# Transformer layer: gated linear attention, strided attention, gated feed-forward, final norm

A Trainium2 kernel in Tile, and a series of changes to it. Each change is traced through the code, then its result is given.

The kernel keeps 512 prompt columns and 32 sample columns side by side in `[128, T]` tiles, with `T` = 544 worked in two halves of `NH` = 272. Weights stream in by DMA; `w_split` cuts each chunk into a rounded part `hi` and a remainder `lo`, and `mm_k` sums three matmuls per product in PSUM. Side work runs as generators in three lanes, advanced one step by each `pump`. After the mixers, `mid` adds the residual, `ffn` runs 22 pairs of up tiles and eight down tiles, and a last normalisation divides by the root mean square, which comes from a ones matmul, `Ln` and `Exp`. Slots are given at a tile's first write, and the semaphores follow from the recorded reads and writes of each tile.

## The inputs

The reference program's inputs, by name, type and shape:

~~~text
x_prompt: float32 [1, 512, 1024]
x_sample: float32 [8, 4, 1024]
state_gla: float32 [1, 8, 4, 128, 256]
cache_kv_w128: float32 [1, 8, 128, 2, 4, 64]
cache_kv_w512: float32 [1, 8, 512, 2, 4, 64]
cache_kv_w2048: float32 [1, 8, 1024, 2, 4, 64]
c_prompt: float32 [1, 1024]
c_sample: float32 [8, 1024]
norm1_g: float32 [1, 1024]
norm2_g: float32 [1, 1024]
w_ada: float32 [1, 1024, 6144]
b_ada: float32 [1, 6144]
w_in: float32 [1, 1024, 7440]
b_in: float32 [1, 7440]
w_alpha2: float32 [1, 16, 512]
b_alpha2: float32 [1, 512]
gla_norm_g: float32 [1, 256]
w_proj_a: float32 [1, 1024, 1024]
w_proj_b: float32 [1, 256, 1024]
w_out: float32 [1, 1024, 1024]
w_up: float32 [1, 1024, 5632]
w_down: float32 [1, 2816, 1024]
normf_g: float32 [1024]
~~~

## The kernel

This version passes the check below. Parts that the changes do not touch are left out, as marked.

~~~python
from contextlib import ExitStack
import numpy as np
import concourse.bass as bass
from concourse import mybir
F32 = mybir.dt.float32
F32R = mybir.dt.float32r
AF = mybir.ActivationFunctionType
ALU = mybir.AluOpType
AX = mybir.AxisListType
PSUM = bass.MemoryType.PSUM
D = 1024
NP = 512
NB = 8
NS = 4
T = NP + NB * NS
NH = T // 2
KD = D // 128
DFF = 2816
KF = DFF // 128
PAST = 1024
EPS = 1e-6
OFF = dict(gq=0, gk=512, gv=1024, gr=2048, glr=3072, dq=3088, dk=3856, dv=4624, ga=5392, gb=6416)
NEG = -1.0e30
FT = {}
# ... lines 25 to 27 left out
NFT = len(FT)
CA = {}
# ... lines 30 to 35 left out
NA = _o
CB = ["cos", "sin", "wal4", "glrw", "bvs", "glam", "m12", "pm0", "pm1", "bvg0", "bvg1", "bvd0", "bvd1"]
NRAW = 2112
GB_ORDER = [("gb", m) for m in range(6)] + [("pb", 0), ("pb", 1), ("gb", 6), ("pb", 2), ("pb", 3), ("gb", 7)]
GB_ORDER += [("pb", m) for m in range(4, 8)]
def up_order():
    seq = []
    for m in range(KF):
        seq += [("u1", m), ("u2", m)]
    return seq
def _tables():
# ... lines 47 to 49 left out
    pos = np.concatenate([np.arange(NP, dtype=f), np.tile(PAST + np.arange(NS, dtype=f), NB)])
# ... lines 51 to 55 left out
def prep(inp):
    f = np.float32
    inp = {k: np.asarray(v) for k, v in inp.items()}
    W = inp["w_in"][0]
    A = {}
    x = np.concatenate([inp["x_prompt"][0], inp["x_sample"].reshape(NB * NS, D)], 0)
    A["xT"] = np.ascontiguousarray(x.T.reshape(KD, 128, T))
    def slab(w):
        k, n = w.shape
        return w.reshape(k // 128, 128, n).transpose(1, 0, 2).reshape(128, -1)
    def ft(n, i):
        return W[:, OFF[n] + 128 * i: OFF[n] + 128 * (i + 1)]
# ... lines 68 to 101 left out
    def adap(c0, c1):
        pcs.append(slab(np.concatenate([wa[:, c0:c0 + 128], wa[:, c1:c1 + 128]], 1)))
# ... lines 104 to 113 left out
    def put(n, v):
        a, b = CA[n]
        ca[:v.shape[0], a:b] = v.reshape(v.shape[0], -1)
# ... lines 117 to 151 left out
    put("gms", np.tile(gms, (4, 1)))
# ... lines 153 to 170 left out
    def putb(n, v, c0=0):
        i = CB.index(n)
        cb[i, :v.shape[0], c0:c0 + v.shape[1]] = v
# ... lines 174 to 208 left out
    def kT(cache):
        k = cache[0][:, :, 0]
        r = k.shape[1]
        return k.reshape(NB, r, 2, 2, 64).transpose(3, 4, 0, 2, 1).reshape(128, NB, 2, r)
    def vv(cache):
        return cache[0][:, :, 1].reshape(NB, -1, 256)
# ... lines 215 to 230 left out
OUTS = {
# ... lines 232 to 244 left out
    def kp(a):
        n = a.shape[2]
        return a.reshape(4, 64, n).transpose(2, 0, 1)
    def vp(a):
        return a.reshape(NP, 4, 64)
# ... lines 250 to 253 left out
    def kb(a):
        r = a.shape[-1]
        return a.reshape(2, 64, NB, 2, r).transpose(2, 4, 3, 0, 1).reshape(NB, r, 4, 64)
# ... lines 257 to 264 left out
    v2 = o["vn2"].reshape(4, 64, 2, 4, 256).transpose(0, 2, 1, 3, 4).reshape(NB, 64, 4, 4, 64)
    rest = o["rest"].reshape(NB, 64, 12, 2, 4, 64)
    used = np.stack([k2[:, :64], v2], 3)
    old = np.concatenate([used, rest], 2).reshape(NB, 1024, 2, 4, 64)
    new = np.stack([k2[:, 64], vnew[2]], 2)
    kv2 = np.concatenate([old, new], 1)[None]
    return (yp, ys, sp, kvp[0], kvp[1], kvp[2], ss, kv0, kv1, kv2)
class Body:
    def __init__(self, tc, I, O):
        self.tc, self.nc, self.I, self.O = tc, tc.nc, I, O
        self.lanes = [[], [], []]
        self.late = []
        self.nid = 0
    def t2(self, name="t", dt=F32, pool=None):
        self.nid += 1
        return (pool or self.heap).tile([128, T], dt, tag="t2", name="%s_%d" % (name, self.nid))
    def kv(self, name="kv"):
        self.nid += 1
        return self.kvp.tile([128, NRAW], F32, tag="kv", name="%s_%d" % (name, self.nid))
    def mm(self):
        self.nid += 1
        return self.pmm.tile([128, 2, 512], F32, tag="mm", name="mm_%d" % self.nid)
    def sd(self):
        self.nid += 1
        return self.psd.tile([128, 512], F32, tag="sd", name="sd_%d" % self.nid)
    def c(self, n):
        a, b = CA[n]
        return self.ca[:, a:b]
    def bias(self, n, i):
        j = CA["bft"][0] + FT[(n, i)]
        return self.ca[:, j:j + 1]
    def nbias(self, n, i):
        j = FT[(n, i)]
        return self.nb[:, j:j + 1]
    def cbt(self, n, w=T):
        t = self.t2(n)
        self.nc.sync.dma_start(t[:, :w], self.I["cb"][CB.index(n)][:, :w])
        return t
    def tick(self, n=1):
        for _ in range(n):
            self.pump()
    def pump(self, lanes=None):
        for l in lanes or range(len(self.lanes)):
            q = self.lanes[l]
            while q:
                try:
                    next(q[0])
                    break
                except StopIteration:
                    q.pop(0)
        late, self.late = self.late, []
        for n, fn in late:
            if n <= 0:
                fn()
            else:
                self.late.append((n - 1, fn))
    def drain(self, l):
        while self.lanes[l]:
            self.pump((l,))
    def later(self, fn, n=1):
        self.late.append((n, fn))
    def store(self, dst, src, n=1):
        self.later(lambda: self.nc.sync.dma_start(dst, src), n)
    def act_set(self, i):
        nc = self.nc
        nc.scalar.add_instruction(mybir.InstLoadActFuncSet(name=nc.get_next_instruction_name(), act_func_set_id=i,
                                                           ins=[], outs=[]))
    def w_init(self):
        self.raw = {}
        self.chunks = {}
        self.npiece = 0
        self.nchunk = 0
        self.pos = 0
        self.total = self.I["wst"].shape[0]
    def w_dma(self, upto):
        while self.npiece < min(upto, self.total):
            self.nid += 1
            t = self.rawp.tile([128, 2048], F32, tag="raw", name="raw_%d" % self.npiece)
            self.nc.sync.dma_start(t, self.I["wst"][self.npiece])
            self.raw[self.npiece] = t
            self.npiece += 1
    def w_split(self, upto):
        while self.nchunk <= min(upto, 2 * self.total - 1):
            c = self.nchunk
            p = c // 2
            self.w_dma(p + 1)
            src = self.raw[p][:, (c % 2) * 1024:(c % 2 + 1) * 1024]
            hi = self.hip.tile([128, 1024], F32R, tag="hi", name="hi_%d" % c)
            lo = self.hip.tile([128, 1024], F32R, tag="lo", name="lo_%d" % c)
            self.nc.scalar.copy(hi, src)
            self.nc.vector.tensor_sub(lo, src, hi)
            self.chunks[c] = (hi, lo)
            self.chunks.pop(c - 4, None)
            self.nchunk += 1
            if c % 2 == 1:
                self.raw.pop(p - 3, None)
                self.w_dma(p + 3)
    def w_heap(self, n):
        assert self.pos % 8 == 0
        assert self.nchunk * 8 <= self.pos + 8
        out = []
        b = self.pos
        self.pos += n
        while b < self.pos:
            w = min(4, self.pos - b)
            c, o = divmod(b, 8)
            if c in self.chunks:
# ... lines 372 to 380 left out
            if b % 16 == 0:
                self.w_dma(b // 16 + 2)
        self.nchunk = max(self.nchunk, -(-self.pos // 8))
        return out
    def w_get(self, n):
        b = self.pos
        self.pos += n
        c, o = divmod(b, 8)
        assert (b + n - 1) // 8 == c
        self.w_split(c + 1)
        hi, lo = self.chunks[c]
        return hi[:, o * 128:(o + n) * 128], lo[:, o * 128:(o + n) * 128]
    @staticmethod
    def halves(ps):
        return [ps[:, 0, :NH], ps[:, 1, :NH]]
    def mm_k(self, outs, w, x, first, last):
        wh, wl = w
        xh, xl = x
        nc = self.nc
        for h in range(2):
            nc.tensor.matmul(outs[h], lhsT=wh, rhs=xh[:, h * NH:(h + 1) * NH], start=first, stop=False)
        for h in range(2):
            nc.tensor.matmul(outs[h], lhsT=wh, rhs=xl[:, h * NH:(h + 1) * NH], start=False, stop=False)
        for h in range(2):
            nc.tensor.matmul(outs[h], lhsT=wl, rhs=xh[:, h * NH:(h + 1) * NH], start=False, stop=last)
    def fm_tile(self, X, ws=None):
        ps = self.mm()
        outs = self.halves(ps)
        n = len(X)
        for k in range(n):
            self.mm_k(outs, ws[k] if ws else self.w_get(1), X[k], k == 0, k == n - 1)
        return ps
    @staticmethod
    def two(t):
        return t[:, :].rearrange("p (h n) -> p h n", h=2)
    def split(self, src, name, pool=None):
        hi = self.t2(name + "h", F32R, pool)
        lo = self.t2(name + "l", F32R, pool)
        self.nc.scalar.copy(hi, src)
        self.nc.vector.tensor_sub(lo, src, hi)
        return hi, lo
    def ada_load(self, p):
        t = self.kv("ada")
        self.nc.sync.dma_start(t[:, :2048], self.I["wada"][p])
        return t
    def ada_mm(self, w, psum):
# ... lines 427 to 433 left out
        sb = self.sm.tile([128, 256], F32, tag="adasb", name="adasb_%d" % self.bump(), bufs=2)
        nc.scalar.copy(sb, pa[:, :256])
        return sb, pa
    def ada_sum(self, t):
        sb, pa = t
        nc = self.nc
        sel = self.c("sel")
        nc.tensor.matmul(pa[:, 256:265], lhsT=sb[:, 0:128], rhs=sel, start=True, stop=True)
        nc.tensor.matmul(pa[:, 272:281], lhsT=sb[:, 128:256], rhs=sel, start=True, stop=True)
        return pa[:, 256:288]
    def ada_shift_scale(self, po, A, B, ng, ish, isc, t):
        nc = self.nc
        ba, b1 = self.c("bada"), self.b1
        nc.vector.tensor_scalar(B[:, t, :], po[:, 0:9], ba[:, 8 * ish + t:8 * ish + t + 1], None, op0=ALU.add)
        nc.vector.tensor_scalar(A[:, t, :], po[:, 16:25], b1[:, 8 * isc + t:8 * isc + t + 1], ng[:, t:t + 1],
                                op0=ALU.add, op1=ALU.mult)
    def ada_gate(self, po, G, ig, t):
        nc = self.nc
        ba = self.c("bada")
        for e in range(2):
            i = 8 * ig + t + e
            nc.vector.tensor_scalar(G[:, t + e, :], po[:, 16 * e:16 * e + 9], ba[:, i:i + 1], None, op0=ALU.add)
# ... lines 456 to 475 left out
    def bc(self, v):
        return v.unsqueeze(2).to_broadcast([128, 8, 4])
    def modulate(self, dst, src, A, B, t, c0=0, c1=T):
        nc = self.nc
        e = min(c1, NP)
        nc.scalar.activation(dst[:, c0:e], src[:, c0:e], AF.Identity, bias=B[:, t, 0:1], scale=A[:, t, 0:1])
        if c1 == T:
            s3 = src[:, NP:T].rearrange("p (b s) -> p b s", s=4)
            d3 = dst[:, NP:T].rearrange("p (b s) -> p b s", s=4)
            nc.vector.tensor_mul(d3, s3, self.bc(A[:, t, 1:9]))
            nc.vector.tensor_add(d3, d3, self.bc(B[:, t, 1:9]))
    def rstd(self, psh, scale, eps):
        nc = self.nc
        r = self.t2("rstd")
        for h in range(2):
            nc.scalar.activation(r[:, h * NH:(h + 1) * NH], psh[h], AF.Ln, bias=eps, scale=scale)
        nc.scalar.activation(r, r, AF.Exp, scale=-0.5)
        return r
    def run(self):
        nc, tc, I, O = self.nc, self.tc, self.I, self.O
        with ExitStack() as es:
            P = lambda **k: es.enter_context(tc.tile_pool(**k))
# ... lines 498 to 503 left out
            with ExitStack() as em:
                Q = lambda **k: em.enter_context(tc.tile_pool(**k))
# ... lines 506 to 514 left out
    def startup(self):
        nc, I = self.nc, self.I
        self.w_init()
        self.ca = self.cp.tile([128, NA], F32, name="ca")
# ... lines 519 to 523 left out
        def load(k):
            if k % 5 < 2:
                ada[k] = self.kv("ada")
            else:
                ada[k] = self.rawp.tile([128, 2048], F32, tag="raw", name="ada_%d" % self.bump())
            nc.sync.dma_start(ada[k][:, :2048], I["wada"][k])
            ws[k] = self.t2("ws")
            nc.sync.dma_start(ws[k][:, :384], I["ws"][k])
        for k in range(5):
            load(k)
        self.ones = self.cp.tile([128, 128], F32, name="ones")
        nc.vector.memset(self.ones, 1.0)
        self.eps = self.cp.tile([128, 2], F32, name="eps")
        nc.vector.memset(self.eps[:, 0:1], EPS)
        nc.vector.memset(self.eps[:, 1:2], EPS * 128.0)
        self.b1 = self.cp.tile([128, 48], F32, name="b1")
        nc.vector.tensor_scalar_add(self.b1, self.c("bada"), 1.0)
        self.csil = self.cp.tile([128, 256], F32, name="csil")
# ... lines 542 to 547 left out
        mk = lambda n: self.cp.tile([128, 8, 9], F32, name=n)
        self.A2, self.B2, self.G1, self.G2 = mk("A2"), mk("B2"), mk("G1"), mk("G2")
        A, B = mk("A1"), mk("B1")
        self.hs = self.cp.tile([128, KD, 32], F32, name="hs")
        self.dec = self.cp.tile([128, 4, 8], F32, name="dec")
        self.fac = self.cp.tile([128, 4, 3, 8], F32, name="fac")
        nc.gpsimd.memset(self.fac, 1.0)
        self.h = []
        with self.tc.tile_pool(name="pstart", bufs=1, space=PSUM) as pp:
            acc = lambda: pp.tile([128, 2, 512], F32, tag="acc", bufs=3, name="acc_%d" % self.bump())
            s1 = lambda: pp.tile([128, 512], F32, tag="s1", bufs=2, name="s1_%d" % self.bump())
# ... lines 559 to 561 left out
            def warm(n):
                for _ in range(n):
                    nc.tensor.matmul(pw[:, 0, :128], lhsT=self.ones, rhs=self.ones, start=True, stop=True)
# ... lines 565 to 576 left out
            def early(k):
                (nc.gpsimd if k % 3 == 2 else nc.vector).tensor_mul(x[k], x[k], r)
                wk = ws.pop(k)
                wh, wl = self.t2("wsh", F32R), self.t2("wsl", F32R)
                nc.scalar.copy(wh[:, :384], wk[:, :384])
                nc.gpsimd.tensor_sub(wl[:, :384], wk[:, :384], wh[:, :384])
                wsp[k] = (wh, wl)
            def prep(k, t):
                self.ada_shift_scale(self.ada_sum(t), A, B, self.c("n1g"), 0, 1, k)
                self.modulate(x[k], x[k], A, B, k)
                self.h.append(self.split(x[k], "h"))
                nc.gpsimd.tensor_copy(self.hs[:, k, :], x[k][:, NP:T])
# ... lines 589 to 628 left out
    def bump(self):
        self.nid += 1
        return self.nid
    def evac_bias(self, ps, n, i):
        t = self.t2(n)
        self.nc.scalar.activation(self.two(t), ps[:, :, :NH], AF.Identity, bias=self.bias(n, i))
        return t
# ... lines 636 to 684 left out
    def gla_head(self, hd):
# ... lines 686 to 712 left out
        S = {}
# ... lines 714 to 716 left out
        for j in range(4):
            nc.tensor.matmul(us[j // 2][:, o(j)], lhsT=klt[:, 128 * j:128 * j + 128], rhs=v(j), start=True, stop=True)
        for j in range(4):
            u, t = us[j // 2][:, o(j)], st[j // 2][:, o(j)]
# ... lines 721 to 728 left out
        for half in range(2):
            ps = self.sd()
            hs = slice(128 * half, 128 * half + 128)
            for j in range(4):
                c = slice(128 * j, 128 * j + 128)
                nc.tensor.matmul(ps[:, c], lhsT=v(j)[:, hs], rhs=att[:, c], start=True, stop=(j == 0))
                if j:
                    nc.tensor.matmul(ps[:, c], lhsT=S[j][:, hs], rhs=qp[:, c], start=False, stop=True)
            self.o[2 * hd + half] = self.t2("o")
            nc.scalar.copy(self.o[2 * hd + half][:, :NP], ps)
        self.qg[hd] = None
        yield
    def s0_load(self, i):
        t = self.kv("s0")
        self.nc.sync.dma_start(t[:, :2048], self.I["s0"][i])
        return t
    def gla_sample(self):
# ... lines 746 to 750 left out
        for i in range(4):
            cur = nxt
            nxt = self.s0_load(i + 1) if i < 3 else None
            for bb in range(2):
                b = 2 * i + bb
                for hd in range(4):
                    nc.tensor.matmul(acc[32 * hd:32 * hd + 32, :256], lhsT=self.qgbd[:, hd, b, :],
                                     rhs=cur[:, (bb * 4 + hd) * 256:(bb * 4 + hd + 1) * 256], start=(b == 0), stop=False)
            yield
        for hd in range(4):
            r = slice(32 * hd, 32 * hd + 32)
            nc.tensor.matmul(acc[r, :256], lhsT=self.ats[r, :], rhs=self.vs[r, :], start=False, stop=True)
        ot = self.sm.tile([128, 256], F32, tag="osT", name="osT", bufs=1)
        nc.scalar.copy(ot, acc[:, :256])
# ... lines 765 to 775 left out
    def gla_state(self):
        nc = self.nc
        def load(n):
            hd, half = divmod(n, 2)
            ts = []
            for i in (2 * half, 2 * half + 1):
                t = self.t2("s0")
                src = self.I["s0"][i].rearrange("p (b h v) -> p b h v", b=2, h=4)[:, :, hd, :]
                nc.sync.dma_start(t[:, :512].rearrange("p (b v) -> p b v", b=2), src)
                ts.append(t)
            return ts
# ... lines 787 to 806 left out
        def masked(n):
            hd, half = divmod(n, 2)
            km = self.t2("klm", F32R)
            nc.gpsimd.tensor_mul(km[0:96, :512].rearrange("p (b k) -> p b k", b=4),
                                 ks[0:96, 128 * hd:128 * hd + 128].unsqueeze(1).to_broadcast([96, 4, 128]),
                                 mb[0:96, 4 * half:4 * half + 4].unsqueeze(2).to_broadcast([96, 4, 128]))
            return km
        km = masked(0)
        yield
        for n in range(8):
# ... lines 817 to 820 left out
            for i in range(2):
                u = self.sd()
                for bb in range(2):
                    nc.tensor.matmul(u[:, 256 * bb:256 * bb + 256], lhsT=kc[0:96, 256 * i + 128 * bb:256 * i + 128 * bb + 128],
                                     rhs=vs[hd // 2][0:96, 256 * (hd % 2):256 * (hd % 2) + 256], start=True, stop=True)
                for bb in range(2):
                    b = 4 * half + 2 * i + bb
# ... lines 828 to 831 left out
                self.store(dst, cur[i][:, :512].rearrange("p (b v) -> p b v", b=2), 0)
            yield
    def v_sample_k(self, pa, k, b, n):
        j = k % 4
        raw = self.raw[b // 16][:, (b % 16) * 128:(b % 16) * 128 + n]
        self.nc.tensor.matmul(pa[32 * j:32 * j + 32, :n], lhsT=self.hs[:, k, :], rhs=raw, start=(k < 4), stop=(k >= 4))
    def gv_slice(self, n):
        nc = self.nc
        bv = self.cbt("bvg%d" % n, 512)
        pa = self.sd()
        ps = [self.mm(), self.mm()]
        for k in range(KD):
            if k in (2, 4, 6):
                self.pump()
            wh, wl = self.w_get(4)
            self.v_sample_k(pa, k, self.pos - 4, 512)
            for tt in range(4):
                out = ps[tt // 2][:, tt % 2, :]
                xh, xl = (t[:, 128 * tt:128 * tt + 128] for t in self.h[k])
                nc.tensor.matmul(out, lhsT=xh, rhs=wh, start=(k == 0), stop=False)
                nc.tensor.matmul(out, lhsT=xh, rhs=wl, start=False, stop=False)
                nc.tensor.matmul(out, lhsT=xl, rhs=wh, start=False, stop=(k == KD - 1))
        for tt in range(4):
            t = self.t2("v")
            nc.vector.tensor_add(t[:, :512], ps[tt // 2][:, tt % 2, :], bv[:, :512])
            self.v[n].append(t)
        sb = self.t2("vsp")
        nc.scalar.copy(sb[:, :512], pa)
        self.pump()
        q = self.sd()
        for e in range(2):
            hd = 2 * n + e
            r = slice(32 * hd, 32 * hd + 32)
            nc.tensor.matmul(q[r, :256], lhsT=self.c("sel32"), rhs=sb[:, 256 * e:256 * e + 256], start=True, stop=True)
        r = slice(64 * n, 64 * n + 64)
        nc.vector.tensor_add(self.vs[r, :], q[r, :256], self.bvs[r, 0:256])
    def dv_group(self, g):
        nc = self.nc
        pa = self.sd()
        ps = [self.mm(), self.mm()]
        for k in range(KD):
            if k == 4:
                self.pump()
            wh, wl = self.w_get(2)
            self.v_sample_k(pa, k, self.pos - 2, 256)
            for tt in range(4):
                out = ps[tt // 2][:, tt % 2, :256]
                sl = slice(128 * tt, 128 * tt + 128) if g == 0 else slice(tt, NP, 4)
                xh, xl = (t[:, sl] for t in self.h[k])
                nc.tensor.matmul(out, lhsT=xh, rhs=wh, start=(k == 0), stop=False)
                nc.tensor.matmul(out, lhsT=xh, rhs=wl, start=False, stop=False)
                nc.tensor.matmul(out, lhsT=xl, rhs=wh, start=False, stop=(k == KD - 1))
        bv = self.bvd[g // 2][:, 256 * (g % 2):256 * (g % 2) + 256]
        va = []
        for i in range(2):
            t = self.t2("va")
            nc.vector.tensor_add(t[:, :512].rearrange("p (t v) -> p t v", t=2), ps[i][:, :, :256],
                                 bv.unsqueeze(1).to_broadcast([128, 2, 256]))
# ... lines 890 to 896 left out
        nc.scalar.copy(sb[:, :256], pa[:, :256])
        self.pump()
        self.pump((0,))
        q = self.sd()
        r = slice(32 * g, 32 * g + 32)
        nc.tensor.matmul(q[r, :256], lhsT=self.c("sel32"), rhs=sb[:, :256], start=True, stop=True)
        nc.vector.tensor_add(self.vsd[r, :], q[r, :256], self.bvs[r, 256:512])
    def rope(self, ps, n, g, pair):
# ... lines 905 to 925 left out
    def attn_pair(self, pair):
        nc = self.nc
        ident = self.c("ident")
        P = {}
        mx = self.sm.tile([128, 2, 12], F32, tag="mx", name="mx%d" % pair, bufs=1)
        own = self.glam[:, 128:256]
        both = self.glam[:, 256:512]
        for e in range(2):
            r = slice(64 * e, 64 * e + 64)
            q0, k0 = self.q[0][pair], self.k[0][pair]
            A, B = self.sd(), self.sd()
            nc.tensor.matmul(A[:, 0:128], lhsT=q0[r, 0:128], rhs=k0[r, 0:128], start=True, stop=True)
            nc.tensor.matmul(A[:, 128:384], lhsT=q0[r, 128:256], rhs=k0[r, 0:256], start=True, stop=True)
            for i in range(2):
                nc.tensor.matmul(B[:, 256 * i:256 * i + 256], lhsT=q0[r, 128 * (i + 2):128 * (i + 3)],
                                 rhs=k0[r, 128 * (i + 1):128 * (i + 3)], start=True, stop=True)
            pa, pb = self.t2("pA"), self.t2("pB")
            nc.vector.tensor_add(pa[:, :384], A[:, :384], self.glam[:, 128:512])
# ... lines 944 to 950 left out
            for g in (1, 2):
                qq, kk = self.q[g][pair], self.k[g][pair]
                C = self.sd()
                for i in range(4):
                    nc.tensor.matmul(C[:, 128 * i:128 * i + 128], lhsT=qq[r, i:NP:4], rhs=kk[r, i:NP:4],
                                     start=True, stop=True)
                pc = self.t2("pC")
                m = self.m12[:, 128 * (g - 1):128 * g]
# ... lines 959 to 971 left out
        M = self.t2("M")
# ... lines 973 to 979 left out
        for i in range(4):
            nc.tensor.matmul(ps[:, 2 * i:2 * i + 2], lhsT=M[0:2, 128 * i:128 * i + 128], rhs=self.c("negi")[0:2, :],
                             start=True, stop=True)
            nc.tensor.matmul(ps[:, 8 + 2 * i:10 + 2 * i], lhsT=M[0:2, i:NP:4], rhs=self.c("negi")[0:2, :],
                             start=True, stop=True)
        nm = self.sm.tile([128, 16], F32, tag="nm", name="nm%d" % pair, bufs=1)
        nc.vector.tensor_copy(nm, ps[:, :16])
        PT = {}
        for e in range(2):
            def ex(t, c0, c1, col):
                nc.scalar.activation(t[:, c0:c1], t[:, c0:c1], AF.Exp, scale=0.125, bias=nm[:, col + e:col + e + 1])
# ... lines 991 to 1021 left out
        for n, (g, i, cols, s, c0, w) in enumerate(seq):
            for e in range(2):
                r = slice(64 * e, 64 * e + 64)
                hd = 2 * pair + e
                rhs = PT[e, s][:, c0:c0 + w]
                f, l = n == 0, n == len(seq) - 1
                nc.tensor.matmul(oa[r, cols], lhsT=self.va[g][i][:, 64 * hd:64 * hd + 64], rhs=rhs, start=f, stop=l)
            for e in range(2):
                r = slice(64 * e, 64 * e + 64)
                rhs = PT[e, s][:, c0:c0 + w]
                f, l = n == 0, n == len(seq) - 1
                nc.tensor.matmul(da[r, cols], lhsT=self.ones[:, 0:64], rhs=rhs, start=f, stop=l)
        yield
        rd = self.t2("rd")
        nc.vector.reciprocal(rd[:, :512], da)
        nc.vector.tensor_mul(self.ob[pair][:, :NP], oa, rd[:, :512])
        yield
    def attn_sample(self):
        nc, I, O = self.nc, self.I, self.O
        ident = self.c("ident")
        qbd = [self.cm.tile([128, 32, 32], F32, tag="bd", name="qbd%d" % p, bufs=2) for p in range(2)]
        for p in range(2):
            nc.gpsimd.memset(qbd[p], 0.0)
        def set_q(g):
            for p in range(2):
                for e in range(2):
                    r = slice(64 * e, 64 * e + 64)
                    nc.gpsimd.tensor_copy(qbd[p][r, :, 2 * p + e], self.qsm[r, 2 * g + p, :])
        def new_k(dst, g, b0, nb):
            for p in range(2):
                nc.gpsimd.tensor_copy(dst(p), self.ksm[:, 2 * g + p, 4 * b0:4 * (b0 + nb)].rearrange("p (b s) -> p b s", s=4))
# ... lines 1053 to 1058 left out
        kt = self.kv("kg0")
        nc.sync.dma_start(kt, I["kg0"])
        set_q(0)
        yield
        k4 = kt[:, :].rearrange("p (b q n) -> p b q n", b=8, q=2)
        new_k(lambda p: k4[:, :, p, 128:132], 0, 0, 8)
        nc.sync.dma_start(O["kn0"], kt[:, :].rearrange("p (b n) -> p b n", b=16)[:, :, 4:132])
        nxt = self.kv("kg1")
        nc.sync.dma_start(nxt[:, :2064], I["kg1"][0])
        yield
        for bq in range(4):
# ... lines 1070 to 1081 left out
        for i in range(4):
            kt = nxt
            k5 = kt[:, :2064].rearrange("p (b q s n) -> p b q s n", b=2, q=2, s=4)
            new_k(lambda p: k5[:, :, p, :, 128], 1, 2 * i, 2)
            nc.sync.dma_start(O["kn1"][i], kt[:, :2064].rearrange("p (b n) -> p b n", n=129)[:, :, 1:129])
            nxt = self.kv("kg")
            if i < 3:
                nc.sync.dma_start(nxt[:, :2064], I["kg1"][i + 1])
            else:
                nc.sync.dma_start(nxt[:, :2080], I["kg2"][0])
            yield
            ps = self.sd()
# ... lines 1094 to 1102 left out
        for i in range(2):
            kt = nxt
            k5 = kt[:, :2080].rearrange("p (b q s n) -> p b q s n", b=4, q=2, s=4)
            new_k(lambda p: k5[:, :, p, :, 64], 2, 4 * i, 4)
            nc.sync.dma_start(O["kn2"][i], kt[:, :2080])
            if i == 0:
                nxt = self.kv("kg")
                nc.sync.dma_start(nxt[:, :2080], I["kg2"][1])
            yield
            ps = self.sd()
# ... lines 1113 to 1119 left out
        M = self.sm.tile([128, 3, 8], F32, tag="sM", name="sM", bufs=1)
# ... lines 1121 to 1127 left out
        den = self.sm.tile([128, 3, 8], F32, tag="sden", name="sden", bufs=1)
# ... lines 1129 to 1137 left out
        dmr = self.sm.tile([128, 8, 4], F32, tag="dmr", name="dmr", bufs=1)
        nc.vector.tensor_mul(dmr, self.c("dm").unsqueeze(1).to_broadcast([128, 8, 4]),
                             den[:, 0, :].unsqueeze(2).to_broadcast([128, 8, 4]))
        pnc = self.sm.tile([128, 96], F32, tag="pnc", name="pnc", bufs=1)
# ... lines 1142 to 1172 left out
        def load_v(i):
            a, b_, c_ = self.t2("vg0"), self.kv("vg1"), self.kv("vg2")
            nc.sync.dma_start(a[:, :512], I["vg0"][i])
            nc.sync.dma_start(b_[:, :2048], I["vg1"][i])
            nc.sync.dma_start(c_[0:64, :2048], I["vg2"][i])
            return a, b_, c_
# ... lines 1179 to 1215 left out
    def ob_split(self):
        self.obs = [self.split(self.ob[p], "ob") for p in range(2)]
        self.ob = None
# ... lines 1219 to 1242 left out
    def gla_outs(self, js):
        for n, j in enumerate(js):
            self.gla_out(j)
            if n % 2 == 1 or n >= 4:
                yield
    def sig_evac(self, ps, n, i):
        e = self.t2("sg")
        self.nc.scalar.activation(self.two(e), ps[:, :, :NH], AF.Sigmoid, bias=self.bias(n, i))
        return e
    def mixers(self):
# ... lines 1253 to 1257 left out
        self.kls = self.cm.tile([128, 128], F32, name="kls")
        self.ats = self.cm.tile([128, 32], F32, name="ats")
        self.vs = self.cm.tile([128, 256], F32, name="vs")
        self.vsd = self.cm.tile([128, 256], F32, name="vsd")
        self.qgbd = self.cm.tile([128, 4, 8, 32], F32, tag="bd", name="qgbd", bufs=2)
        nc.gpsimd.memset(self.qgbd, 0.0)
        self.qsm = self.cm.tile([128, 6, 32], F32, name="qsm")
        self.ksm = self.cm.tile([128, 6, 32], F32, name="ksm")
# ... lines 1266 to 1291 left out
        for pair in range(2):
            for g in range(3):
                for n in ("dk", "dq"):
# ... lines 1295 to 1297 left out
                    if (pair, g, n) == (0, 2, "dk"):
                        L1.append(self.gla_sample())
                    self.pump()
        self.drain(0)
        self.drain(1)
# ... lines 1303 to 1317 left out
        for j in range(8):
            ps = self.fm_tile(self.h)
            self.gr[j] = self.evac_bias(ps, "gr", j)
            self.pump()
            if j == 3:
                self.drain(0)
# ... lines 1324 to 1326 left out
        for m in range(2):
            ps = self.fm_tile(self.h)
            sg[m] = self.sig_evac(ps, "ga", m)
            self.pump()
        assert len(self.oa) == 8
        mpa = {}
        for m in range(8):
# ... lines 1334 to 1336 left out
            mpa[m] = t
            self.pump()
            if 1 <= m < 7:
                ps = self.fm_tile(self.h)
                sg[m + 1] = self.sig_evac(ps, "ga", m + 1)
                self.pump()
        self.oa = None
        self.x = [self.t2("x1") for _ in range(KD)]
        self.mg = []
        prev = None
        for n, m in GB_ORDER:
            if n == "gb":
# ... lines 1349 to 1351 left out
                sg[m] = self.sig_evac(ps, "gb", m)
                self.pump()
                if m == 4:
                    self.drain(0)
                    self.ob_split()
                    for k in range(KD):
                        nc.sync.dma_start(self.x[k], I["xT"][k])
                continue
            ps = self.fm_tile(self.obs)
# ... lines 1361 to 1371 left out
    COLS = ((0, NH), (NH, T))
    def residual(self, ph, G, m, half):
        nc = self.nc
        x = self.x[m]
        g = G[:, m, 0:1]
        if half == 0:
            nc.vector.scalar_tensor_tensor(out=x[:, :NH], in0=ph, scalar=g, in1=x[:, :NH], op0=ALU.mult, op1=ALU.add)
            return
        n1 = NP - NH
        nc.vector.scalar_tensor_tensor(out=x[:, NH:NP], in0=ph[:, :n1], scalar=g, in1=x[:, NH:NP],
                                       op0=ALU.mult, op1=ALU.add)
        tmp = self.sm.tile([128, 32], F32, tag="rtmp", name="rtmp_%d" % self.bump(), bufs=2)
        t3 = tmp[:, :].rearrange("p (b s) -> p b s", s=4)
        nc.vector.tensor_mul(t3, ph[:, n1:NH].rearrange("p (b s) -> p b s", s=4), self.bc(G[:, m, 1:9]))
        nc.vector.tensor_add(x[:, NP:T], x[:, NP:T], tmp)
    def sumsq_add(self, m):
        nc = self.nc
        s = self.t2("sq")
        nc.scalar.activation(s, self.x[m], AF.Square)
        if m == 0:
            self.ssq = s
        else:
            nc.gpsimd.tensor_add(self.ssq, self.ssq, s)
    def sumsq_half(self, m, half):
        nc = self.nc
        c0, c1 = self.COLS[half]
        if half == 0:
            self.sqh[m] = self.t2("sq")
        s = self.sqh[m]
        nc.scalar.activation(s[:, c0:c1], self.x[m][:, c0:c1], AF.Square)
        nc.vector.tensor_add(self.ssq[:, c0:c1], self.ssq[:, c0:c1], s[:, c0:c1])
    def last_two(self, X, w6, w7, G, between):
        ps = {6: self.mm(), 7: self.mm()}
        self.sqh = {}
        for half in range(2):
            for m, ws in ((6, w6), (7, w7)):
                out = ps[m][:, half, :NH]
                self.half_tile(out, X, ws, half)
                if (m, half) == (7, 1):
                    between()
                self.residual(out, G, m, half)
                if half:
                    self.nc.gpsimd.tensor_copy(self.xs[:, m, :], self.x[m][:, NP:T])
                self.sumsq_half(m, half)
                if (m, half) == (6, 1):
                    self.last_rstd(0)
    def last_rstd(self, half, more=None):
        nc = self.nc
        c0, c1 = self.COLS[half]
        if half == 0:
            self.rst = self.t2("rst")
        s, r = self.ssq, self.rst
        ps = self.sd()
        nc.tensor.matmul(ps[:, :NH], lhsT=self.ones, rhs=s[:, c0:c1], start=True, stop=more is None)
        if more is not None:
            nc.tensor.matmul(ps[:, :NH], lhsT=self.ones, rhs=more[:, c0:c1], start=False, stop=True)
        nc.scalar.activation(r[:, c0:c1], ps[:, :NH], AF.Ln, bias=self.eps[:, 0:1], scale=1.0 / D)
        nc.scalar.activation(r[:, c0:c1], r[:, c0:c1], AF.Exp, scale=-0.5)
    def half_tile(self, out, X, ws, half, k0=0, k1=None):
        c0, c1 = self.COLS[half]
        n = len(X)
        for k in range(k0, n if k1 is None else k1):
            (wh, wl), (xh, xl) = ws[k], X[k]
            self.nc.tensor.matmul(out, lhsT=wh, rhs=xh[:, c0:c1], start=(k == 0), stop=False)
            self.nc.tensor.matmul(out, lhsT=wh, rhs=xl[:, c0:c1], start=False, stop=False)
            self.nc.tensor.matmul(out, lhsT=wl, rhs=xh[:, c0:c1], start=False, stop=(k == n - 1))
    def mid(self):
        L0, L1, L2 = self.lanes
        nc = self.nc
        self.xs = self.hs
        ws = {}
        for m in range(6):
            ps = self.fm_tile(self.mg, ws=ws.pop(m, None))
            for h in range(2):
                self.residual(ps[:, h, :NH], self.G1, m, h)
            nc.gpsimd.tensor_copy(self.xs[:, m, :], self.x[m][:, NP:T])
            self.sumsq_add(m)
            if m == 3:
                ws[4] = self.w_heap(KD)
                ws[5] = self.w_heap(KD)
                self.ws3 = self.w_heap(8)
            elif m == 4:
                ws[6] = self.w_heap(KD)
                ws[7] = self.w_heap(KD)
            else:
                if m == 5:
                    self.ws3 += self.w_heap(16)
                    self.act_set(6)
            self.pump()
        self.h2 = [None] * KD
        self.xa = [None] * KD
# ... lines 1463 to 1465 left out
        self.drain(1)
        self.pump()
    def h2_half(self, k, half):
        nc = self.nc
        c0, c1 = self.COLS[half]
        e = min(c1, NP)
        A, B = self.A2, self.B2
# ... lines 1473 to 1476 left out
        xa, x = self.xa[k], self.x[k]
        nc.vector.scalar_tensor_tensor(out=xa[:, c0:e], in0=x[:, c0:e], scalar=A[:, k, 0:1], in1=self.rst[:, c0:e],
                                       op0=ALU.mult, op1=ALU.mult)
        nc.scalar.activation(hi[:, c0:e], xa[:, c0:e], AF.Identity, bias=B[:, k, 0:1])
        if half == 1:
            if k == 0:
                xs = self.xs
                v = lambda t: t[:, :, 1:9].unsqueeze(3).to_broadcast([128, KD, 8, 4])
                x4 = xs[:, :, :].rearrange("p k (b s) -> p k b s", s=4)
                nc.gpsimd.tensor_mul(xs, xs, self.rst[:, NP:T].unsqueeze(1).to_broadcast([128, KD, 32]))
                nc.gpsimd.tensor_mul(x4, x4, v(A))
                nc.gpsimd.tensor_add(x4, x4, v(B))
            nc.gpsimd.tensor_copy(hi[:, NP:T], self.xs[:, k, :])
            nc.gpsimd.tensor_sub(lo[:, NP:T], self.xs[:, k, :], hi[:, NP:T])
        def rest():
            nc.vector.scalar_tensor_tensor(out=lo[:, c0:e], in0=xa[:, c0:e], scalar=B[:, k, 0:1], in1=hi[:, c0:e],
                                           op0=ALU.add, op1=ALU.subtract)
        return rest
    def h2_next(self, k, half):
        self.pend.append(self.h2_half(k, half))
        if len(self.pend) > 1:
            self.pend.pop(0)()
    def up_evac(self, n, m, halves, hs=(0, 1)):
        nc = self.nc
        if n == "u1" and hs[0] == 0:
            self.su[m] = self.t2("su")
        t = self.su[m]
        for h in hs:
            sl = slice(h * NH, (h + 1) * NH)
            if n == "u1":
                nc.scalar.activation(t[:, sl], halves[h], AF.Silu)
            else:
                nc.vector.tensor_mul(t[:, sl], halves[h], t[:, sl])
        if n == "u2" and hs[-1] == 1:
            self.act[m] = self.split(self.su.pop(m), "act", self.heap2 if m < 7 else None)
    def ffn(self):
# ... lines 1513 to 1516 left out
        uo = up_order()
        ps3 = [[t] for t in self.halves(self.mm()) + [self.mm()[:, 0, :NH]]]
        ws = self.ws3
        for half in range(2):
            for k in range(0 if half else 3, KD):
                self.h2_next(k, half)
            self.pend.pop(0)()
            if half == 1:
                for i in range(3):
                    self.up_evac(*uo[i], ps3[i], (0,))
                    ps3[i].append(self.sd()[:, :NH])
                self.w_split(self.pos // 8 + 1)
            c0, c1 = self.COLS[half]
            seq = [(k, m) for k in range(KD) for m in range(3)]
            seq = [(0, 0), (0, 1), (1, 0), (1, 1), (0, 2), (1, 2)] + seq[6:]
            for k, m in seq:
                hi, lo = self.h2[k]
                wh, wl = ws[3 * k + m]
                out = ps3[m][half]
                nc.tensor.matmul(out, lhsT=wh, rhs=hi[:, c0:c1], start=(k == 0), stop=False)
                nc.tensor.matmul(out, lhsT=wl, rhs=hi[:, c0:c1], start=False, stop=False)
                nc.tensor.matmul(out, lhsT=wh, rhs=lo[:, c0:c1], start=False, stop=(k == KD - 1))
                if (half, k, m) == (0, 2, 0):
                    self.last_rstd(1)
        h2 = self.h2
        self.h2 = self.xa = self.ws3 = None
        self.rst = self.ssq = self.sqh = ws = None
        L0.append(self.copy_rest())
        for i in range(3):
            self.up_evac(*uo[i], ps3[i], (1,))
        for i in range(3, 2 * KF):
            ps = self.fm_tile(h2)
            self.up_evac(*uo[i], self.halves(ps))
            self.pump()
        h2 = None
        act = self.act
        ws = []
        L1.append(self.last_weights(ws))
        for m in range(7):
            ps = self.fm_tile(act)
            for h in range(2):
                self.residual(ps[:, h, :NH], self.G2, m, h)
            self.sumsq_add(m)
            nc.scalar.mul(self.x[m], self.x[m], self.c("nfg")[:, m:m + 1])
            if m == 6:
                self.act_set(6)
            self.pump()
        while any(self.lanes) or self.late:
            self.pump()
        def out(half):
            c0, c1 = self.COLS[half]
            x7 = self.x[7][:, c0:c1]
            nc.scalar.mul(x7, x7, self.c("nfg")[:, 7:8])
            for j in range(4):
                y = self.t2("yout")
                for i in (2 * j, 2 * j + 1):
                    eng = nc.gpsimd if i in (3, 5) else nc.vector
                    eng.tensor_mul(y[:, (i % 2) * NH:(i % 2 + 1) * NH], self.x[i][:, c0:c1], self.rst[:, c0:c1])
                (nc.scalar if j % 2 and half else nc.sync).dma_start(
                    O["y"][2 * j:2 * j + 2, :, c0:c1].rearrange("m p t -> p m t"),
                    y[:, :2 * NH].rearrange("p (m t) -> p m t", m=2))
        pss = [self.mm()[:, 0, :NH] for _ in range(2)]
        self.sqh = {}
        for half in range(2):
            ps = pss[half]
            self.half_tile(ps, act, ws, half, 0, 12)
            if half == 1:
                self.last_rstd(0, self.sqh[7])
                out(0)
            self.half_tile(ps, act, ws, half, 12, KF)
            self.residual(ps, self.G2, 7, half)
            c0, c1 = self.COLS[half]
            if half == 0:
                self.sqh[7] = self.t2("sq")
            nc.scalar.activation(self.sqh[7][:, c0:c1], self.x[7][:, c0:c1], AF.Square)
        self.last_rstd(1, self.sqh[7])
        out(1)
    def last_weights(self, ws):
        prev = None
        for i in range(7):
            nxt = None
            if i < 6:
                nxt = self.t2("wlast")
                self.nc.sync.dma_start(nxt[:, :512], self.I["wlast"][i])
            if prev is not None:
                hi, lo = self.t2("wh", F32R), self.t2("wl", F32R)
                self.nc.scalar.copy(hi[:, :512], prev[:, :512])
                self.nc.vector.tensor_sub(lo[:, :512], prev[:, :512], hi[:, :512])
                ws += [(hi[:, 128 * j:128 * j + 128], lo[:, 128 * j:128 * j + 128]) for j in range(4)]
            prev = nxt
            yield
    def copy_rest(self):
        for b in range(NB):
            for hf in range(2):
                self.nc.sync.dma_start(self.O["rest"][b, 32 * hf:32 * hf + 32], self.I["rest"][b, 32 * hf:32 * hf + 32])
                yield
def build(tc, I, O):
    Body(tc, I, O).run()
def kernel(**inputs):
    import concourse.bacc as _bacc
    import concourse.tile as _tile
    from concourse.bass_utils import run_bass_kernel_spmd as _run
    nc = _bacc.Bacc("TRN2", target_bir_lowering=False, num_devices=1)
    arrays, I, O = {}, {}, {}
    for name, a in prep(inputs).items():
        arrays["in_%s_dram" % name] = a
        I[name] = nc.dram_tensor("in_%s_dram" % name, a.shape, F32, kind="ExternalInput").ap()
    for name, shape in OUTS.items():
        O[name] = nc.dram_tensor("out_%s_dram" % name, shape, F32, kind="ExternalOutput").ap()
# ... lines 1626 to 1630 left out
~~~

## The check

Each version is built for the chip and then run in the instruction-level simulator with its race detector on. The run must end, and the outputs must be finite and agree with the reference within bounds. A version can fail by a data race (a PSUM bank conflict among them), a semaphore race, a deadlock, NaN or inf, wrong values, a read of memory that it has not written, or a refusal by the build. The simulator fills memory that was never written with NaN and refuses most reads of bytes that still belong to an earlier tile. Tile gives a tile its slot at its first write; tiles of one tag take their slots in the order in which the code first writes them, while other ready work may be reordered; a deadlock over slots is found when the kernel is built.

## Change 1, to the kernel above

~~~diff
--- before.py
+++ after.py
@@ -1567,14 +1567,10 @@
             c0, c1 = self.COLS[half]
             x7 = self.x[7][:, c0:c1]
             nc.scalar.mul(x7, x7, self.c("nfg")[:, 7:8])
-            for j in range(4):
-                y = self.t2("yout")
-                for i in (2 * j, 2 * j + 1):
-                    eng = nc.gpsimd if i in (3, 5) else nc.vector
-                    eng.tensor_mul(y[:, (i % 2) * NH:(i % 2 + 1) * NH], self.x[i][:, c0:c1], self.rst[:, c0:c1])
-                (nc.scalar if j % 2 and half else nc.sync).dma_start(
-                    O["y"][2 * j:2 * j + 2, :, c0:c1].rearrange("m p t -> p m t"),
-                    y[:, :2 * NH].rearrange("p (m t) -> p m t", m=2))
+            for i in range(8):
+                eng = nc.gpsimd if i % 3 == 2 else nc.vector
+                eng.tensor_mul(self.x[i][:, c0:c1], self.x[i][:, c0:c1], self.rst[:, c0:c1])
+                (nc.scalar if i % 2 and half else nc.sync).dma_start(O["y"][i][:, c0:c1], self.x[i][:, c0:c1])
         pss = [self.mm()[:, 0, :NH] for _ in range(2)]
         self.sqh = {}
         for half in range(2):
~~~

In `out`, the products with `self.rst` are written back into `self.x[i]`, and each of the eight tiles is stored by its own DMA, in place of paired products in a `yout` tile. Two things are to be checked: whether every other read of the overwritten columns of `self.x[i]` is ordered before the in-place multiply, and whether the eight stores of each half fill the same parts of `O["y"]`.

`COLS` cuts the 544 columns at 272. For tiles 0 to 6, `residual`, the `Square` in `sumsq_add` and `nc.scalar.mul(self.x[m], ...)` all stand in the `for m in range(7)` loop, ahead of either call of `out`; the reads of `self.x[k]` in `h2_half` come before that loop. For tile 7, `Square` reads columns 0:272 in the pass for half 0, and `out(0)` is called in the next pass. The `residual` and `Square` that follow it touch only columns 272:544, which `out(0)` leaves alone. Inside `out`, each multiply stands before the DMA of the same columns, and the tile accesses give that DMA its wait.

The old target had axes `m p t`, with columns `(i % 2) * NH` onward of `y` going to plane `i`. `O["y"][i][:, c0:c1]` names that plane, 128 rows and the same 272 columns. Eight planes in two halves make 16 blocks that cover 8 × 128 × 544 once. GpSimd multiplies tiles 2 and 5; `x` and `rst` both come from `t2`, whose `x` tiles DMA fills. The Trainium skill's PSUM page bars DMA from PSUM, so the operands lie in SBUF.

Verdict: it passes the check.

Result: the version passed the check.

## Change 2, to the kernel above

~~~diff
--- before.py
+++ after.py
@@ -1581,7 +1581,7 @@
             ps = pss[half]
             self.half_tile(ps, act, ws, half, 0, 12)
             if half == 1:
-                self.last_rstd(0, self.sqh[7])
+                self.last_rstd(0)
                 out(0)
             self.half_tile(ps, act, ws, half, 12, KF)
             self.residual(ps, self.G2, 7, half)
~~~

The call of `last_rstd` for the first half in the last loop of `ffn` no longer passes `self.sqh[7]`. Two things are to be checked: whether the single matmul into `ps` opens and closes its accumulation group over all the columns that `Ln` reads, and whether columns `0:NH` of `self.ssq` hold the squares of all eight tiles of `self.x` when that call reads them.

With `more` left at None, the first matmul carries `start=True` and `stop=True`. It reads `s[:, c0:c1]`, 272 columns, and writes `ps[:, :NH]`, 272 fp32 columns or 1088 bytes, inside one 2 KiB bank. `Ln` reads exactly those columns, so the group is whole and nothing stale is added.

After `self.rst = self.ssq = self.sqh = ws = None`, `sumsq_add(0)` binds `self.ssq` to tile 0's squares, and `m` from 1 to 6 adds six more: seven tiles. Tile 7's squares go by `nc.scalar.activation(self.sqh[7][:, c0:c1], ...)` into `self.sqh[7]`, and no line there adds them to `self.ssq`. They reached the sum through `more` alone.

The call for half 0 therefore sums 7 × 128 = 896 squares, while `scale=1.0 / D` still divides by 1024. The missing term is positive, so `Exp` with `scale=-0.5` gives too large a factor: for equal tiles sqrt(8/7), about 7 percent above, far more than rounding. `out(0)` multiplies prompt columns 0:272 by it. The call for half 1 still passes `self.sqh[7]`, so columns 272:544 stay right; the first 272 of the 512 prompt columns come out wrong.

Verdict: it gives wrong values.

Result: the version gave wrong values.

~~~text
output 0 (1, 512, 1024): relative error 4.278e-02 (under 2e-2 is asked for); farthest at (0, 48, 82): -8.351251602172852 for -7.576661586761475
output 1 (8, 4, 1024): relative error 7.204e-06 (under 2e-2 is asked for); farthest at (7, 2, 424): -6.546271800994873 for -6.54636812210083
output 2 (1, 1, 4, 128, 256): relative error 5.373e-06 (under 2e-2 is asked for); farthest at (0, 0, 3, 88, 65): -17.893356323242188 for -17.893606185913086
output 3 (1, 1, 128, 2, 4, 64): relative error 5.292e-07 (under 2e-2 is asked for); farthest at (0, 0, 78, 0, 3, 46): 1.8715579509735107 for 1.8715554475784302
output 4 (1, 1, 512, 2, 4, 64): relative error 5.367e-07 (under 2e-2 is asked for); farthest at (0, 0, 385, 0, 2, 29): 2.394819974899292 for 2.3948168754577637
[cut]
~~~

## Change 3, to the kernel above

~~~diff
--- before.py
+++ after.py
@@ -1422,9 +1422,7 @@
             self.rst = self.t2("rst")
         s, r = self.ssq, self.rst
         ps = self.sd()
-        nc.tensor.matmul(ps[:, :NH], lhsT=self.ones, rhs=s[:, c0:c1], start=True, stop=more is None)
-        if more is not None:
-            nc.tensor.matmul(ps[:, :NH], lhsT=self.ones, rhs=more[:, c0:c1], start=False, stop=True)
+        nc.tensor.matmul(ps[:, :NH], lhsT=self.ones, rhs=s[:, c0:c1], start=True, stop=True)
         nc.scalar.activation(r[:, c0:c1], ps[:, :NH], AF.Ln, bias=self.eps[:, 0:1], scale=1.0 / D)
         nc.scalar.activation(r[:, c0:c1], r[:, c0:c1], AF.Exp, scale=-0.5)
     def half_tile(self, out, X, ws, half, k0=0, k1=None):
~~~

`last_rstd` now sums `self.ssq` with one matmul that both starts and stops the group, and its parameter `more` stays in the signature unused. Two things are to be checked: whether `self.ssq` contains every tile's squares at each call of `last_rstd`, in `ffn` as in `last_two`, and whether that one matmul leaves `ps[:, :NH]` complete for the `Ln` activation.

`last_two` calls `self.last_rstd(0)` after tile 6 of half 1. By then `sumsq_add` has summed tiles 0 to 5 and `sumsq_half` has added tiles 6 and 7 over columns 0:272, so that sum has eight tiles. The half 1 passes add columns 272:544 for the `self.last_rstd(1)` that stands inside the first matmul loop of `ffn`. Neither call passes `more`.

At the end of `ffn` it is otherwise. `self.ssq` is set to None, rebuilt by `sumsq_add` for `m` in `range(7)`, and never given tile 7. Those squares lie in `self.sqh[7]`, which `self.last_rstd(0, self.sqh[7])` and `self.last_rstd(1, self.sqh[7])` hand over as `more`, a parameter that no line of the body now reads.

The matmul itself opens and closes its group over 272 fp32 columns of one bank, so `Ln` reads a finished sum. That sum holds 896 squares divided by 1024. `rst` is too large in both halves, by about 7 percent when the tiles are alike, and `out` multiplies all 544 columns by it. Prompt and sample outputs are both wrong by far more than rounding.

Verdict: it gives wrong values.

Result: the version gave wrong values.

~~~text
output 0 (1, 512, 1024): relative error 5.853e-02 (under 2e-2 is asked for); farthest at (0, 48, 82): -8.351251602172852 for -7.576661586761475
output 1 (8, 4, 1024): relative error 6.988e-02 (under 2e-2 is asked for); farthest at (4, 0, 488): 9.689349174499512 for 8.828402519226074
output 2 (1, 1, 4, 128, 256): relative error 5.373e-06 (under 2e-2 is asked for); farthest at (0, 0, 3, 88, 65): -17.893356323242188 for -17.893606185913086
output 3 (1, 1, 128, 2, 4, 64): relative error 5.292e-07 (under 2e-2 is asked for); farthest at (0, 0, 78, 0, 3, 46): 1.8715579509735107 for 1.8715554475784302
output 4 (1, 1, 512, 2, 4, 64): relative error 5.367e-07 (under 2e-2 is asked for); farthest at (0, 0, 385, 0, 2, 29): 2.394819974899292 for 2.3948168754577637
[cut]
~~~
